# A change to a kernel

A Trainium2 kernel in raw Bass. Each change is traced through the code before it is run; then its result is given, and at the end why.

## The inputs

From the reference program:

~~~python
D_MODEL = 1024
BATCH = 1
SEQ = 512
DEPTH = 1
CHUNK = 64
Q_BLOCK = 128
EPS = 1e-6
DIFF_HEADS = 8
DIFF_DH = 64
DIFF_W = DIFF_HEADS * 2 * DIFF_DH
CH_HEADS = 8
CH_DH = 64
CH_W = CH_HEADS * CH_DH
CH_LEFT = 8
REL_CLIP = 128
PEER_HEADS = 8
PEER_NKEYS = 128
PEER_NEXP = PEER_NKEYS * PEER_NKEYS
PEER_DKEY = 128
PEER_TOPK = 16
PEER_BLOCK = 128
IN_SIZES = (DIFF_W, DIFF_W, DIFF_W, CH_W, CH_W, CH_W, D_MODEL, D_MODEL)
IN_COLS = sum(IN_SIZES)
IN_SPLITS = tuple(int(s) for s in np.cumsum(IN_SIZES)[:-1])
DEPTH_2 = 2
N_META = 16
N_MIXERS = 3
LEAD_PAD = (-N_META) % CHUNK
RMS_EPS = 1e-6
D_FF = 4 * D_MODEL
GDN_QK_HEADS = 8
GDN_V_HEADS = 16
GDN_HEAD_DIM = 128
GDN_CONV = 4
GDN_QK_DIM = GDN_QK_HEADS * GDN_HEAD_DIM
GDN_V_DIM = GDN_V_HEADS * GDN_HEAD_DIM
GDN_CONV_DIM = 2 * GDN_QK_DIM + GDN_V_DIM
GDN_IN = GDN_CONV_DIM + GDN_V_DIM + 2 * GDN_V_HEADS
MLSTM_HEADS = 8
MLSTM_QK_DIM = D_MODEL // 2
MLSTM_V_DIM = D_MODEL
MLSTM_DQK = MLSTM_QK_DIM // MLSTM_HEADS
def setup_inputs(seed=0):
    out = dict(first_inputs(seed))
    for name, value in second_inputs(seed + 1).items():
        if name != "x":
            out[name + "_2"] = value
    return out
def setup_inputs(seed=0):
    import zlib
    import numpy as np
    out = dict(_drawn_inputs(seed))
    spreads = {}
    factors = {'b_gate': 8.0,
     'diff_lk1': 2.774,
     'diff_lq2': 2.903,
     'diff_subln_w': 4.244,
     'chunk_rel_bias': 6.502,
     'norm2_w': 8.0,
     'peer_u': 2.943,
     'gdn_norm_2': 4.399,
     'mlstm_norm_2': 27.931,
     'ffn_norm_2': 3.299}
    for name, (base, spread) in spreads.items():
        noise = np.random.default_rng([zlib.crc32(name.encode()), seed]).standard_normal(out[name].shape)
        drawn = base * np.exp(spread * noise) if base else spread * noise
        out[name] = jnp.asarray(drawn.astype(out[name].dtype))
    for name, factor in factors.items():
        out[name] = (out[name] * factor).astype(out[name].dtype)
    return out
~~~

## The kernel

This version passes the check below. Parts that the changes do not touch are left out, as marked.

~~~python
from contextlib import ExitStack
import math
import numpy as np
import concourse.bass as bass
from concourse import mybir
ALU = mybir.AluOpType
ACT = mybir.ActivationFunctionType
F32 = mybir.dt.float32
F32R = mybir.dt.float32r
U32 = mybir.dt.uint32
AX = mybir.AxisListType.X
NEG = -1.0e30
# ... lines 13 to 18 stand in the diff
EARLY = 4
HALVES = [(0, 272), (272, 528)]
EXP_AND_LN = 6
LAM0 = 0.8 - 0.6
SHARED = dict(
    mdec="dec", mqk="kk", mvt="vtr", mkt="ktr", mo="so", msn="sn", if_mm="ba_mm", mdup_mm="dup_mm",
    mcum="cum", mdd="dd", mw="attn", mke="ke", mst="st", mog="og", mlp="lpd", mnum="r",
    mdup="dup", ml_exp="dec_exp", ml_in="gdn_in", mec="ec", mdd_exp="dd_exp", mbv="vd", mn="vn", mden="o",
    mz="gz", mrr="rr", mdupx="dupx", mddm="ddm", mqe="qe", mrz="rz", mrst="rst", if_w="ba_w", gwh="bah", gwl="bal")
SHARED.update(oh="xh", mh="xh", ogh="xh", mogh="xh", ol="xl", ml="xl", ogl="xl", mogl="xl", gmax="gsum", gsub="gsum")
SHARED["if"] = "ba"
SHARED.update(rows0="row0", rows1="row1", beta0="row2", beta1="row3", rows_out="g_out0", ecum="ba")
SHARED.update(dot="eq", rw="eq", rsum="eq", row_add="eq", list="eq", xt_mm="tk", row_tr="tk", xt="gexp", rgelu="gexp",
# ... lines 32 to 60 left out
    def wait_ge(self, name, *key):
        if self.q is None:
            return
        v = self.signals.value[name, key]
        sem = SHARED.get(name, name)
        if v > self.seen.get(sem, 0):
            self.q.wait_ge(self.signals.sem(sem), v)
            self.seen[sem] = v
# ... lines 69 to 131 left out
class Ring:
    def __init__(self, bufs, last=None, given=()):
        self.bufs, self.at, self.slot, self.before = bufs, {}, {}, {}
        self.free = [(j, tuple(given)) for j in range(len(bufs))]
        self.last = last
    def can(self, below=99):
        return any(j < below for j, _ in self.free)
    def take(self, key, below=99):
        assert self.can(below), ("no buffer has been given back", key)
        assert key not in self.at, key
        n = next(n for n, (j, _) in enumerate(self.free) if j < below)
        j, given = self.free.pop(n)
        self.at[key], self.slot[key], self.before[key] = self.bufs[j], j, given
        if self.last is not None:
            self.before[key] = self.last.get(self.bufs[j], ())
        return self.bufs[j]
    def place(self, key, buf, *given):
        self.at[key], self.before[key] = buf, given
    def give(self, key, *given):
        if key not in self.slot:
            return
        j = self.slot[key]
        self.free.append((j, given))
        if self.last is not None:
            self.last[self.bufs[j]] = given
# ... lines 157 to 160 left out
def weave(main, side):
    for k in side:
        for _ in range(k):
            next(main, None)
    for _ in main:
        pass
def merge(*streams):
    live = [[0, i, steps, n] for i, (steps, n) in enumerate(streams)]
    while live:
        live.sort(key=lambda s: (s[0] / s[3], s[1]))
        for s in live:
            k = next(s[2], None)
            if k is None:
                live.remove(s)
                break
            if k:
                s[0] += k
                break
        else:
            raise AssertionError("every stream waits")
def plan():
# ... lines 182 to 192 left out
    yield from (("u", j) for j in range(4 * AHEAD))
    for i in range(32 - AHEAD):
        f, c = 12 * i, 4 * (AHEAD + i)
# ... lines 196 to 199 left out
        if i < 31 - AHEAD:
            yield from (("u", c + 4 + j) for j in (0, 1))
        yield ("v", f + 8)
        if i < 31 - AHEAD:
# ... lines 204 to 206 left out
        for half in range(2):
# ... lines 208 to 239 left out
COLS = dict(norm1=(0, 8), norm2=(8, 8), final=(16, 8), attn0=(24, 8), attn1=(32, 8), ffn0=(40, 8), ffn1=(48, 8),
            bgate=(56, 16), conv=(72, 128), gdnn=(200, 1), mln=(201, 8), subln=(209, 1))
class Group:
    def __init__(self, ring, weights, x, width, needs, pieces):
        self.ring, self.weights, self.x, self.width, self.needs = ring, weights, x, width, needs
# ... lines 245 to 248 left out
def build(nc, X, out, scratch, scratch2, scratch3):
    ctx = ExitStack()
    with ctx:
# ... lines 252 to 274 left out
        def do(kind, *args):
            ORDER.append((kind, args))
# ... lines 277 to 280 left out
        def fence():
            do("fence", n_fence[0])
            n_fence[0] += 1
            return [("fence_" + e, n_fence[0] - 1) for e in ("pe", "dv", "ac", "po")]
# ... lines 285 to 290 left out
        def send():
            while todo and RAWR.can(room.get(todo[0][0], (RAW, 0))[0]):
                name, i = todo.pop(0)
# ... lines 294 to 298 left out
                arriving.append(n)
        def prepare(most=RAW):
            while most and arriving and WS.can(room.get(SLABS[arriving[0]].name, (0, SPLIT))[1]):
                n = arriving.pop(0)
# ... lines 303 to 305 left out
                s.lo = "po" if s.name == "u" and s.i < 4 * AHEAD else "dv"
                do("split", n)
                RAWR.give(n, ("w_lo_" + s.lo, n, 8 - s.parts))
                ready.append(n)
                send()
        def more_room(names, n_raw, n_ws, given, at):
# ... lines 312 to 316 left out
            for i in range(n_raw):
                RAWR.bufs.append(alloc("raw", 1024))
                RAWR.free.append((RAW + i, tuple(given)))
            for i in range(n_ws):
                WS.bufs.append(alloc2("w", 8, 128))
                WS.free.append((SPLIT + i, tuple(given)))
# ... lines 323 to 327 left out
        def slab(name, i):
# ... lines 329 to 331 left out
            n = ready.pop(0)
            assert (SLABS[n].name, SLABS[n].i) == (name, i), (SLABS[n].name, SLABS[n].i, name, i)
            return n
        def done_with(n, g):
            WS.give(n, ("dense", g))
            prepare()
        GROUPS = []
        def group(ring, weights, x, width, needs=None, pieces=None):
            g = len(GROUPS)
            ring.take(("g", g))
            GROUPS.append(Group(ring, weights, x, width, needs or (lambda k: ()), pieces or [len(weights)]))
            return g
        def dense(g):
            n = len(GROUPS[g].weights)
# ... lines 346 to 353 left out
        def dense_now(g):
            for _ in dense(g):
                pass
# ... lines 357 to 379 left out
        PD = banks(0, 1, 2)
        PA = banks(3, 4, 5, 6, 7)
# ... lines 382 to 404 left out
        def sums_begin(wname, halves, ring):
            for a, b in halves:
                key = (wname, a)
                SUMS.append(key)
                ring.take(key)
                RMS[key] = (ring, [H[:, k, a:b] for k in range(8)], b - a, 1.0 / 1024, ())
        def sums_part(wname, a, k, *need):
            key = (wname, a)
            SQ.take(("sq",) + key + (k,))
            SQ.give(("sq",) + key + (k,), ("ssum",) + key + (k,))
            do("rms_part", key, k, need)
# ... lines 416 to 438 left out
        OCH, OCL = alloc2("oc", 4, 512)
# ... lines 440 to 448 left out
        sums_begin("norm1", [(16, 528)], PD)
        for k in range(8):
            sums_part("norm1", 16, k, f"x_in{k // 2}", 0)
# ... lines 452 to 462 left out
        SC = Ring([alloc("sc", 8) for _ in range(12)])
        OO = Ring([alloc("oo", 512) for _ in range(1)])
        ATT_G = {}
        BR = {}
        TILES = [(u, i) for u in range(12) for i in range(4)]
        def of(h, l, a=0, b=512):
            return lambda k: (h[:, k, a:b], l[:, k, a:b])
        def first_unit():
            ns = [slab("w_att", kind) for kind in range(3)]
            for kind, r in enumerate((QT, KT, VT)):
                r.take(0)
                ATT_G[0, kind] = group(PD, by_slab(ns[kind]), of_x(16, 528), 512, lambda k: xn(16, k))
            VF.take(0)
            dense_together([ATT_G[0, kind] for kind in range(3)])
            for kind in range(3):
# ... lines 478 to 480 left out
                done_with(ns[kind], g)
        def proj_att(u):
            for kind in range(3):
# ... lines 484 to 488 left out
                g = ATT_G[u, kind] = group(PD, by_slab(n), of_x(16, 528), 512, lambda k: xn(16, k))
# ... lines 490 to 494 left out
                done_with(n, g)
                yield 1
        def values_as_rows(u):
            PA.take(("vt", u))
            do("att_vt", u)
            VF.give(u, ("vt", u))
            PA.give(("vt", u), ("v", u))
        def maps(u):
            return (0,) if u < 8 else (0, 1)
        def scores(u, i):
# ... lines 505 to 507 left out
            for m in range(2):
                PA.take(("sc", u, i, m))
                S1.take((u, i, m))
                SC.take((u, i, m))
                PA.give(("sc", u, i, m), ("biased", u, i, m))
# ... lines 513 to 531 left out
        def values(u, i):
            if i == 0:
                PA.take(("po", u))
            for m in maps(u):
                do("values", u, i, m)
# ... lines 537 to 551 left out
        def split_out(u):
            if u < 8:
                RT.give(("att", u), ("on", u))
            do("att_split", u)
            OO.give(u, ("ol", u))
        def attend(first, last):
            for j in range(first, last):
                done, rest = (TILES[x] if 0 <= x < 48 else None for x in (j - 2, j - 1))
                ended = TILES[j - 3][0] if 0 <= j - 3 < 48 and TILES[j - 3][1] == 3 else None
# ... lines 561 to 566 stand in the diff
                    transp(*done)
                    yield 1
                if j < 48:
                    do("exps", *TILES[j])
                if rest:
                    weigh(*rest)
                    yield 1
                if ended is not None and ended < 8:
                    do("rms_inv", ("att", ended))
                if done:
                    values(*done)
# ... lines 578 to 581 left out
        def gate(fb, n):
            s = slab("w_gate", 2 * fb + n)
            g = BR[fb, n] = group(PD, by_slab(s), of_x(16, 528), 512)
            yield from dense(g)
            done_with(s, g)
# ... lines 587 to 590 left out
        def branch_diff(fb):
            s = slab("w_bd", fb)
            g = BR[fb, 2] = group(PD, by_slab(s), of(ODH, ODL), 512)
            yield from dense(g)
            done_with(s, g)
            do("gated", fb, 0)
            given_back(g, "gated", fb, 0)
            yield 1
        def early_gates():
            for fb in range(EARLY):
                yield from gate(fb, 0)
# ... lines 602 to 614 stand in the diff
            if fb >= EARLY:
                for _ in gate(fb, 0):
                    pass
                for _ in branch_diff(fb):
                    pass
            for _ in gate(fb, 1):
                pass
            if fb % 2 == 0:
                sc = slab("w_bc", fb // 2)
            g = BR[fb, 3] = group(PD, [(sc, 4 * (fb % 2) + k) for k in range(4)], of(OCH, OCL), 512)
            dense_now(g)
            if fb % 2:
                done_with(sc, g)
            do("gated", fb, 1)
            given_back(g, "gated", fb, 1)
# ... lines 630 to 635 stand in the diff
            dense_now(g)
            done_with(s, g)
            do("resid", g, fb, 16, 528)
# ... lines 639 to 648 stand in the diff
        AF = Ring([alloc("af", NT) for _ in range(4)])
        xn2 = normed("norm2", [(16, 528)])
# ... lines 651 to 658 stand in the diff
                done_with(s, g)
                AF.take(j)
                do("spill", j)
                given_back(g, "gelu", j)
                AF.give(j, (f"spill{AF.slot[j]}", j))
                yield 1
        FS_FIRST = alloc("fs", 4, NT)
# ... lines 666 to 671 left out
        do("keys")
        WQ = {}
        for hs in ((0, 1, 2), (3,), (4,), (5,), (6,), (7,)):
            ss = [slab("w_q", h) for h in hs]
            for h, s in zip(hs, ss):
                WQ[h] = group(PD, by_slab(s), of_x(16, 528), 512, lambda k: xn2(16, k))
            dense_together([WQ[h] for h in hs])
            for h, s in zip(hs, ss):
                done_with(s, WQ[h])
                do("query", h)
                given_back(WQ[h], "query", h)
        SS = alloc("ss", 16, 128)
# ... lines 684 to 695 left out
        TK = alloc("tk", 3, 128)
# ... lines 697 to 700 left out
        g_done = (("g_out0", NT // 32 - 2), ("g_out1", NT // 32 - 1))
# ... lines 702 to 707 left out
        GJ = Ring([alloc("gj", NT // 32, 4, 32) for _ in range(2)])
        AA_BUFS = [alloc2("aa", 4, NT)]
# ... lines 710 to 720 left out
        AA_BUFS.append(alloc2("aa", 4, NT))
        FS = Ring([FS_FIRST, alloc("fs", 4, NT)])
# ... lines 723 to 734 left out
        def rows(first, last):
            ring, _ = row_of(first)
            ahead = len(ring.bufs) - 1
            for n in range(first, min(first + ahead, last)):
                ring.take(n)
                do("row", n)
            for n in range(first, last):
                if n + ahead < last:
# ... lines 743 to 745 left out
                if kind == "u":
                    do("row_dot", n, k)
                    if k % 16 == 15:
                        do("row_gelu", k // 16)
# ... lines 750 to 752 left out
                    do("row_sum", n, k)
                ring.give(n, used(n))
                yield 1
        rows_a = tuple(used(n) for n in range(ROWS_FIRST - 4, ROWS_FIRST))
        GJ.free = [(n, select_done + rows_a) for n in range(2)]
        AA.free = [(0, select_done + rows_a), (1, g_done)]
        FS.free = [(0, ()), (1, g_done)]
# ... lines 760 to 775 stand in the diff
                do("picked", tl)
                for s in range(2):
                    do("pick", tl, s)
                    yield 8
                if tl == 0:
# ... lines 781 to 794 stand in the diff
                for q8 in range(4):
                    G_MEM["o1"].take((tb, q8))
                    G_MEM["o2"].take((tb, q8))
                    for q in range(2):
                        PA.take(("oh", tb, q8, q))
                        PA.give(("oh", tb, q8, q), ("gb", tb, q8, q))
                    do("onehot", tb, q8)
                    next(more, None)
                    yield 5.5
                    G_MEM["o1"].give((tb, q8), ("ohmm", tb, q8, 1))
# ... lines 805 to 811 stand in the diff
            if g < AHEAD:
                FS.take(g)
                do("fetch", g)
        def weighted(g):
            AA.take(g)
            for j in range(5):
                if j < 4:
# ... lines 819 to 825 left out
        def neurons(g, js):
            if 0 in js:
                AA.take(g)
            for j in js:
                s = slab("u", g * 4 + j)
                d = NEUR[g * 4 + j] = group(PD, by_slab(s), of_x(A0, 528), NT)
                dense_now(d)
                AF.take((g, j))
                do("gelu", g, j)
                given_back(d, "gelu", g * 4 + j)
                done_with(s, d)
                for i in [j - 1] * (j > 0) + [3] * (j == 3):
                    do("low", AF.at[g, i], g, i)
                    AF.give((g, i), ("al", g, i))
# ... lines 840 to 847 stand in the diff
                                            lambda j: (("al", g, j),))
                    for _ in dense(d):
# ... lines 850 to 864 stand in the diff
        do("ba_load")
        more = rows(ROWS_FIRST, 256)
        def some(n):
            for _ in range(n):
                if next(more, None) is not None:
                    yield 1
        for n, g in enumerate(order):
            if n == 8:
                do("ba_split")
            if n + 2 < 32:
# ... lines 875 to 887 stand in the diff
            else:
                step, side = back(g), some(9)
                neurons(then, (0, 1))
                for x in range(8):
                    next(step)
                    if x % 2:
                        next(side, None)
                neurons(then, (2, 3))
                for _ in step:
                    next(side, None)
        sums_part("final", 16, 7, "resid", BACK[order[-1], 7])
        sums_end("final", [(16, 528)])
        fence()
        top[0] = base
        do("meta_in")
        sums_begin("attn0", HALVES, PA)
        for k in range(8):
            norm_block("final", 16, 528, k, to_h=True)
            for a, _ in HALVES:
                sums_part("attn0", a, k, "hn", "final", 16, k)
        sums_end("attn0", HALVES)
        def ffn(layer):
# ... lines 910 to 919 left out
            for half in range(2):
                for fbs in [(0, 1, 2)] + [(fb,) for fb in range(3, 16)]:
                    ss = [slab(f"up{layer}", 16 * half + fb) for fb in fbs]
                    for a, b in HALVES:
                        gs = [group(PD, by_slab(s), of_x(a, b), b - a, lambda k, a=a: xf(a, k)) for s in ss]
# ... lines 925 to 930 left out
                    for s, g in zip(ss, gs):
                        done_with(s, g)
                summing = half == 1 and layer == 0
                if summing:
                    sums_begin("attn1", HALVES, PD)
                for fb in range(8):
                    ws = [slab(f"down{layer}", 4 * fb + 2 * half + q) for q in range(2)]
                    for a, b in HALVES:
                        g = group(PA, by_slab(ws[0]) + by_slab(ws[1]), of(FH, FL, a, b), b - a,
                                  lambda k, a=a, half=half: (("fl", layer, half, k, a),))
                        dense_now(g)
                        do("resid", g, fb, a, b)
                        given_back(g, "resid", g)
                        if summing and (fb or a):
                            sums_part("attn1", *last)
                        last = (a, fb, "resid", g)
                    for s in ws:
                        done_with(s, g)
                if summing:
                    sums_part("attn1", *last)
# ... lines 951 to 955 left out
        def last_outputs(layer, names, xs, signal, ring):
            ws = [slab(*n) for n in names]
            key = f"ffn{layer}"
            oh, ol = xs
            sums_begin(key, HALVES, PA)
            behind = []
            for hf, (a, b) in enumerate(HALVES):
                for fb in range(8):
                    g = group(PD, [(w, fb) for w in ws],
                              lambda e, a=a, b=b: (oh[:, e, a:b], ol[:, e, a:b]), b - a,
                              lambda e, hf=hf: ((signal, names[0][1] // 2, e, hf),))
                    dense_now(g)
                    do("resid", g, fb, a, b)
                    given_back(g, "resid", g)
                    behind.append((a, fb, "resid", g))
                    if len(behind) > 2:
                        sums_part(key, *behind.pop(0))
# ... lines 973 to 980 left out
            for x in behind:
                sums_part(key, *x)
            for s in ws:
                done_with(s, g)
# ... lines 985 to 1009 left out
        QS = Ring([QK[:, i, :, :] for i in (1, 3)])
        KS = Ring([QK[:, i, :, :] for i in (0, 2, 4)])
        VD = Ring([alloc("vd", 9, 2, 64) for _ in range(3)])
        ZG = Ring([alloc("z", 2, 576)])
        OX = Ring([alloc2("og", 2, 528)])
# ... lines 1015 to 1079 left out
        def dense_gdn(t):
            later = []
            def step():
                for x in later:
                    x[0] -= 1
                while later and later[0][0] <= 0:
                    later.pop(0)[1]()
            def after(k, f):
                later.append([k, f])
# ... lines 1089 to 1109 left out
            for p, ns in ((t, (0, 1, 2, 3)), (t - 2, (4, 5))):
# ... lines 1111 to 1117 left out
                for n in ns:
# ... lines 1119 to 1123 left out
                    for hf, (a, b) in enumerate(HALVES):
                        g = PJ[p, n, hf] = group(PD, by_slab(s), of_x(a, b), b - a, lambda k, a=a: xa(a, k))
                        for _ in dense(g):
                            step()
# ... lines 1128 to 1142 left out
                        step()
                        yield 1
                    done_with(s, g)
            p = t - 3
            if 0 <= p < 7:
# ... lines 1148 to 1150 left out
                oh, ol = OX.at[p]
                for fb in range(8):
                    for a, b in HALVES:
                        g = group(PD, [(w, fb) for w in ws],
                                  lambda e, a=a, b=b: (oh[:, e, a:b], ol[:, e, a:b]), b - a,
                                  lambda e, p=p: (("ogl", p, e),))
                        for _ in dense(g):
                            step()
                            yield 1
                        do("resid", g, fb, a, b)
                        given_back(g, "resid", g)
                        step()
                        yield 1
                for s in ws:
                    done_with(s, g)
# ... lines 1166 to 1240 left out
        def scan_gdn(p):
            ST.take(p)
            for c in range(9):
                if c:
                    PA.take(("ks", p, c))
                    RC.take((p, c))
                    do("scan_r", p, c)
                    PA.give(("ks", p, c), ("r", p, c))
# ... lines 1249 to 1291 left out
        for t in range(10):
            streams = [(dense_gdn(t), 64 * (t < 8) + 32 * (2 <= t < 10) + 32 * (t > 2))]
            if t == 0:
                streams.append((gates_gdn(), 22))
            if 0 <= t - 1 < 8:
                streams.append((levels_gdn(t - 1), 37))
            if t > 1:
                streams.append((scans(t), 8 * (t > 2) + 26 * (t < 10)))
            merge(*streams)
# ... lines 1301 to 1310 left out
        fence()
# ... lines 1312 to 1370 left out
        def dense_ml(t):
            for p, ns in ((t, (0, 1, 2, 3)), (t - 1, (4, 5))):
# ... lines 1373 to 1382 left out
                if p == 0 and ns[0] == 0:
                    ss = [slab("w_ml", n) for n in range(3)]
                    for hf, (a, b) in enumerate(HALVES):
                        gs = [group(PD, by_slab(s), of_x(a, b), b - a, lambda k, a=a: xm(a, k)) for s in ss]
# ... lines 1387 to 1392 left out
                    for s, g in zip(ss, gs):
                        done_with(s, g)
                    ns = (3,)
                for n in ns:
                    s = slab("w_ml", 6 * p + n)
                    for hf, (a, b) in enumerate(HALVES):
                        g = MJ[p, n, hf] = group(PD, by_slab(s), of_x(a, b), b - a, lambda k, a=a: xm(a, k))
# ... lines 1400 to 1403 left out
                    done_with(s, g)
            p = t - 2
            if 0 <= p < 3:
# ... lines 1407 to 1409 left out
                oh, ol = OX1.at[p]
                for fb in range(8):
                    for a, b in HALVES:
                        g = group(PD, [(w, fb) for w in ws],
                                  lambda e, a=a, b=b: (oh[:, e, a:b], ol[:, e, a:b]), b - a,
                                  lambda e, p=p: (("mogl", p, e),))
                        yield from dense(g)
                        do("resid", g, fb, a, b)
                        given_back(g, "resid", g)
                        yield 1
                for s in ws:
                    done_with(s, g)
# ... lines 1422 to 1519 left out
        for t in range(5):
            streams = [(dense_ml(t), 64 * (t < 4) + 32 * (1 <= t < 5) + 32 * (t > 1))]
            if t == 0:
                streams.append((gates_ml(), 18))
            if t:
                streams.append((chains(t), 10 * (t > 1) + 26 * (t < 5)))
            merge(*streams)
# ... lines 1527 to 1556 left out
        def pe_program(pe):
            def fence(i):
                pe.drain().then_inc("fence_pe", i)
                for e in ENGINES[1:]:
                    pe.wait_ge("fence_" + e, i)
# ... lines 1562 to 1564 left out
            def dense(g, k):
                G = GROUPS[g]
# ... lines 1567 to 1569 left out
                n, ko = G.weights[k]
# ... lines 1571 to 1575 left out
                last = k == len(G.weights) - 1
                pe.mm(out, hi[:, ko, :], xh, k == 0, False)
                pe.mm(out, hi[:, ko, :], xl, False, False)
                i = pe.mm(out, lo[:, ko, :], xh, False, last)
                if last:
# ... lines 1581 to 1604 left out
            def scores(u, i):
                N = 128 * (i + 1)
                pe.wait_ge("qkv", u, 1)
                for m in range(2):
                    ps = PS[clear(pe, PA, ("sc", u, i, m))]
# ... lines 1610 to 1617 left out
            def values(u, i, m):
# ... lines 1619 to 1629 left out
            def key_scores(tl, s, hh):
                ps = PS[clear(pe, PA, ("ks", tl, s, hh))]
                pe.wait_ge("query", 7)
                pe.wait_ge("keys", 0)
                for h in range(4):
                    i = pe.mm(ps[:, h * 128:(h + 1) * 128],
                              QP[s * 64:s * 64 + 64, 4 * hh + h, tl * 128:(tl + 1) * 128],
                              KEY[s * 64:s * 64 + 64, 4 * hh + h, :])
                i.then_inc("ks", tl, s, hh)
            def x_rows(half):
                ps = PS[clear(pe, PA, ("xt", half))]
                for n in range(4):
                    k = 4 * half + n
                    pe.wait_ge("xl", "norm2", 16, k)
                    o = ps[:, n * 128:(n + 1) * 128]
                    pe.mm(o, XH[:, k, 16:A0].bitcast(F32), IDENT, True, False)
                    i = pe.mm(o, XL[:, k, 16:A0].bitcast(F32), IDENT, False, True)
                i.then_inc("xt_mm", half)
            def row_sums(half):
                ps = PS[clear(pe, PA, ("row_sums", half))]
                pe.wait_ge("rsum", 127)
                for n in range(4):
# ... lines 1652 to 1658 stand in the diff
                    i = pe.tr(ps[:, n * 128:(n + 1) * 128], TK[:, n, :], IDENT)
                i.then_inc("tk", tl)
            def onehot(tb, q8):
                pe.wait_ge("oh1", tb, q8)
                pe.wait_ge("oh2", tb, q8, 7)
                o1, o2 = G_MEM["o1"].at[tb, q8], G_MEM["o2"].at[tb, q8]
                for q in range(2):
# ... lines 1666 to 1687 left out
            def pair(p, g):
# ... lines 1689 to 1691 left out
                first, second = sorted((2 * KS.slot[p], 2 * QS.slot[p] + 1))
                for n in range(3):
                    i = pe.mm(ps[:, n * 128:(n + 1) * 128].rearrange("p (e i) -> p e i", e=2),
                              KD2[:, 3 * g + n, :], QK[:, first:second + 1:second - first, 3 * g + n, :])
# ... lines 1696 to 1729 left out
            def scan_r(p, c):
                ps = PS[clear(pe, PA, ("ks", p, c))]
# ... lines 1732 to 1808 left out
            def ml_scan(p, c):
# ... lines 1810 to 1814 left out
                    pe.wait_ge("mqe", p, g)
                    pe.wait_ge("mst", p, c - 1)
                bv, dd, ec = BV1.at[p][:, c, :], DD1.at[p][:, c, :], EC1.at[p][:, c, :]
                for x, o in ((bv, 0), (ONES, 128)):
                    i = pe.mm(ps[:, o:o + 128], x, dd, True, c == 0)
                    if c:
                        i = pe.mm(ps[:, o:o + 128], ST1.at[p, c][:, o:o + 128], ec, False, True)
# ... lines 1822 to 1828 stand in the diff
                ml_dup=ml_dup, ml_decay=ml_decay, ml_pairs=ml_pairs, ml_state=ml_state, ml_scan=ml_scan))
        def dv_program(dv):
            def fence(i):
                dv.drain().then_inc("fence_dv", i)
                for e in ("pe", "ac", "po"):
                    dv.wait_ge("fence_" + e, i)
            def constants():
# ... lines 1836 to 1860 left out
            def resid(g, fb, a, b):
                ps = PS[GROUPS[g].ring.at["g", g]][:, 0:b - a]
                dv.wait_ge("dense", g)
                dv.tt(H[:, fb, a:b], H[:, fb, a:b], ps, ALU.add).then_inc("resid", g)
# ... lines 1865 to 1875 left out
            def scores(u, i):
                N = 128 * (i + 1)
                for m in range(2):
                    ps = PS[PA.at["sc", u, i, m]][:, 0:N]
# ... lines 1880 to 1915 left out
            def att_split(u):
# ... lines 1917 to 1920 left out
                hi, lo = (ODH[:, u, :], ODL[:, u, :]) if u < 8 else (OCH[:, u - 8, :], OCL[:, u - 8, :])
                dv.wait_ge("oh", u)
                dv.tt(lo, o, hi.bitcast(F32), ALU.subtract).then_inc("ol", u)
            def gated(fb, n):
                g = BR[fb, 2 + n]
                dv.wait_ge("dense", g)
                dv.wait_ge("gate", fb, n)
                dv.tt(G1.at[fb, n], G1.at[fb, n], PS[PD.at["g", g]], ALU.mult).then_inc("gated", fb, n)
            def merge(fb):
                t = G1.at[fb, 0]
                dv.wait_ge("gated", fb, 1)
                dv.tt(t, t, G1.at[fb, 1], ALU.add).then_inc("merged", fb)
                dv.wait_ge("mh", fb)
                dv.tt(MGL[:, fb, :], t, MGH[:, fb, :].bitcast(F32), ALU.subtract).then_inc("ml", fb)
            def top16(tl, w):
                if w < 2:
                    dv.wait_ge("ss", tl, w, 1)
# ... lines 1938 to 1970 left out
            def pick(tl, s):
# ... lines 1972 to 1982 left out
                if tl:
                    dv.wait_ge(*(("tk", tl - 1) if tl > 1 else ("list", 1)))
# ... lines 1985 to 2000 left out
            def weights(tl):
                soft_weights(tl)
            def listed():
# ... lines 2004 to 2028 left out
            def row_sums(half):
                dv.wait_ge("row_tr", half)
                h = H[:, 4 * half:4 * half + 4, 16:A0]
                dv.tt(h, h, PS[PA.at["row_sums", half]].rearrange("p (k t) -> p k t", k=4), ALU.add).then_inc(
                    "row_add", half)
# ... lines 2034 to 2100 left out
            def l2(p, n):
                yc, r = YC.at[p, n], RT.at[p, n]
                dst = clear(dv, (QS, KS)[n], p)
                sc = 128.0 ** -0.5 if n == 0 else 1.0
                dv.wait_ge("rinv", "l2", p, n, 1)
                dv.wait_ge("gz", 16)
                dv.stt(dst[:, 0, 48:64], yc[:, 0:16], sc, r[:, 0:16], ALU.mult, ALU.mult).then_inc("qk", p, n, 0)
                dv.stt(dst[:, 1:9, :], yc[:, 16:528].rearrange("p (c i) -> p c i", i=64), sc,
# ... lines 2109 to 2158 left out
            def scan_r(p, c):
# ... lines 2160 to 2162 left out
                dv.stt(rc, PS[PA.at["ks", p, c]][:, 0:128], NBE[:, c, p:p + 1], flat_pair(VD.at[p])[:, c, :],
# ... lines 2164 to 2185 left out
            def gdn_split(p, e, hf):
                oh, ol = OX.at[p]
# ... lines 2188 to 2190 left out
                dv.tt(ol[:, e, a:b], ZG.at[p][:, e, 48 + a:48 + b], oh[:, e, a:b].bitcast(F32), ALU.subtract).then_inc(
# ... lines 2192 to 2256 left out
            def ml_split(p, e, hf):
                oh, ol = OX1.at[p]
# ... lines 2259 to 2261 left out
                dv.tt(ol[:, e, a:b], ZM.at[p][:, e, 48 + a:48 + b], oh[:, e, a:b].bitcast(F32), ALU.subtract).then_inc(
                    "mogl", *key)
            program(dv, dict(
                fence=fence, constants=constants, split=split, norm=norm, resid=resid, lam=lam, scores=scores,
                weigh=weigh, att_split=att_split, gated=gated, merge=merge, top16=top16, pairs=pairs, picked=picked,
                pick=pick, weights=weights, low=low, listed=listed, row_dot=row_dot, row_weight=row_weight,
                row_sum=row_sum, row_sums=row_sums, onehot=onehot, gelu=gelu, weighted=weighted,
# ... lines 2269 to 2274 left out
        def ac_program(ac):
            def fence(i):
                ac.drain().then_inc("fence_ac", i)
                for e in ("pe", "dv", "po"):
                    ac.wait_ge("fence_" + e, i)
# ... lines 2280 to 2335 left out
            def att_copy(u, kind):
# ... lines 2337 to 2339 left out
                ac.copy(b, PS[PD.at["g", g]]).then_inc("qkv", u, kind)
# ... lines 2341 to 2360 left out
            def att_split(u):
# ... lines 2362 to 2364 left out
                else:
                    ac.wait_ge("oo", u)
                    ac.copy(OCH[:, u - 8, :], OO.at[u]).then_inc("oh", u)
            def gate(fb, n):
                g = BR[fb, n]
                t = clear(ac, G1, (fb, n))
                ac.wait_ge("dense", g)
                ac.act(t, PS[PD.at["g", g]], ACT.Sigmoid, bias=col("bgate", 8 * n + fb)).then_inc("gate", fb, n)
            def merge(fb):
                ac.wait_ge("merged", fb)
                ac.copy(MGH[:, fb, :], G1.at[fb, 0]).then_inc("mh", fb)
            def keys():
                ac.dma(KEY, X["keys"].rearrange("p (k t) -> p k t", k=8)).then_inc("keys", 0)
            def query(h):
                g = WQ[h]
                ac.wait_ge("dense", g)
                ac.copy(QP[:, h, :], PS[PD.at["g", g]]).then_inc("query", h)
            def spill(j):
# ... lines 2383 to 2385 left out
                ac.act(f, PS[PD.at["g", g]][:, 0:NT], ACT.Gelu).then_inc("gelu", j)
                ac.wait_ge("gelu", j)
                ac.dma(scratch2[j], f).then_inc(f"spill{AF.slot[j]}", j)
            def key_scores(tl, s, hh):
                a0 = s * 8 + hh * 4
                if tl:
                    ac.wait_ge("top", tl - 1, s, 7)
                ac.wait_ge("ks", tl, s, hh)
                ac.copy(SS[:, a0:a0 + 4, :], PS[PA.at["ks", tl, s, hh]].rearrange("p (a b) -> p a b", a=4)).then_inc(
                    "ss", tl, s, hh)
            def listed():
                ac.wait_ge("gsub", 0)
                ac.act(TK[:, 2, :].rearrange("p (h k) -> p h k", h=8), CV, ACT.Exp).then_inc("gexp", 0)
            def x_rows(half):
                ac.wait_ge("xt_mm", half)
                ac.copy(XT[:, 512 * half:512 * half + 512], PS[PA.at["xt", half]]).then_inc("xt", half)
            def row_gelu(b):
                ac.wait_ge("dot", 16 * b + 15)
                c = slice(16 * b, 16 * b + 16)
                ac.act(GA[:, c], HID[:, c], ACT.Gelu).then_inc("rgelu", b)
# ... lines 2406 to 2412 stand in the diff
            def onehot(tb, q8):
                gb = clear(ac, G_MEM["gb"], tb)
                for q in range(2):
                    c0 = q8 * 8 + q * 4
                    ac.wait_ge("ohmm", tb, q8, q)
                    ac.copy(gb[:, :, c0:c0 + 4].rearrange("p b t -> p t b"),
                            PS[PA.at["oh", tb, q8, q]].rearrange("p (t b) -> p t b", t=4)).then_inc("gb", tb, q8, q)
            def g_out(tb):
                ac.wait_ge("gb", tb, 3, 1)
                ac.dma(scratch[:, :, tb, :].rearrange("g p x -> p g x"),
                       G_MEM["gb"].at[tb].rearrange("p (g j) t -> p g (j t)", g=32)).then_inc(f"g_out{tb % 2}", tb)
# ... lines 2424 to 2427 left out
            def gelu(g, j):
# ... lines 2429 to 2431 left out
                ac.act(f, PS[PD.at["g", d]][:, 0:NT], ACT.Gelu).then_inc("gelu", g * 4 + j)
# ... lines 2433 to 2435 left out
            def relu2(layer, half, fb, a, b, g):
                f = clear(ac, FTR[layer], (half, fb, a))[:, 0:b - a]
                ac.wait_ge("dense", g)
                ac.act(f, PS[PD.at["g", g]][:, 0:b - a], ACT.Relu).then_inc("relu", g)
# ... lines 2440 to 2487 left out
            def gdn_take(p, n, hf):
                g = PJ[p, n, hf]
                a, b = HALVES[hf]
                ps = PS[PD.at["g", g]][:, 0:b - a]
# ... lines 2492 to 2557 left out
            def ml_take(p, n, hf):
                g = MJ[p, n, hf]
                a, b = HALVES[hf]
                ps = PS[PD.at["g", g]][:, 0:b - a]
# ... lines 2562 to 2592 left out
                ac.copy(flat_pair(VD1.at[p])[:, c, :], ps[:, 0:128]).then_inc("mn", p, c)
                ac.act(den[:, c, :], ps[:, 128:256], ACT.Abs).then_inc("mden", p, c)
            def ml_split(p, e, hf):
                oh, _ = clear(ac, OX1, p)
                a, b = (0, 528) if hf is None else HALVES[hf]
                key = (p, e) if hf is None else (p, e, hf)
                ac.wait_ge("mog", p, 2 if hf is None else 1 + hf, 1)
                ac.copy(oh[:, e, a:b], ZM.at[p][:, e, 48 + a:48 + b]).then_inc("mogh", *key)
# ... lines 2601 to 2607 stand in the diff
                scan_v=scan_v, scan_s=scan_s, gdn_split=gdn_split,
                ml_load=ml_load, gw_split=gw_split, ml_if=ml_if, ml_softplus=ml_softplus, ml_dup=ml_dup, ml_exp=ml_exp,
                ml_take=ml_take, ml_decay=ml_decay, ml_pairs=ml_pairs, ml_scan=ml_scan, ml_split=ml_split))
        def po_program(po):
            def fence(i):
                po.drain().then_inc("fence_po", i)
                for e in ("pe", "dv", "ac"):
                    po.wait_ge("fence_" + e, i)
# ... lines 2616 to 2642 left out
            def g_written(f):
                for n in range(2):
                    po.wait_ge(f"g_out{n}", 6 + n)
                for n in range(4):
                    po.wait_ge(f"spill{n}", 4 * AHEAD - 4 + n)
# ... lines 2648 to 2719 left out
            def ml_dup(n):
                last = CUM1[:, :, 63:64].to_broadcast([8, 9, 64])
# ... lines 2722 to 2724 left out
                if n == 1:
                    po.tt(RR1[2], last, RR1[0], ALU.subtract).then_inc("mrr", 1)
                if n == 2:
                    po.tcopy(RR1[1], last).then_inc("mrr", 2)
# ... lines 2729 to 2746 left out
            program(po, dict(
                fence=fence, constants=constants, split=split, att_bias=att_bias, row=row,
                rows_in=rows_in, beta_in=beta_in, gdn_dup=gdn_dup, gdn_zero=gdn_zero, keys_twice=keys_twice, decay=decay, pair=pair, times_z=times_z,
                ml_dup=ml_dup, ml_zero=ml_zero, ml_decay=ml_decay))
        def sp_program(sp):
# ... lines 2752 to 2760 left out
            def fetch(g):
                fs = clear(sp, FS, g)
                for n in range(4):
                    sp.wait_ge(f"spill{n}", 4 * g + n)
                sp.dma(fs, scratch2[4 * g:4 * g + 4].rearrange("j p t -> p j t")).then_inc(f"fs{FS.slot[g]}", g)
            def store():
                sp.wait_ge("resid", len(GROUPS) - 1)
# ... lines 2768 to 2786 left out
def kernel(**inputs):
    import concourse.bacc as bacc
    from concourse.bass_utils import run_bass_kernel_spmd as run
    I = {k: np.asarray(v) for k, v in inputs.items()}
# ... lines 2791 to 2820 left out
    order = [x for h in range(8) for x in (h, 8 + h, 16 + h)] + [x for h in range(4) for x in (24 + h, 28 + h, 32 + h)]
    arr["w_att"] = w[order]
# ... lines 2823 to 2827 left out
    arr["keys"] = c(I["peer_keys"][0].transpose(1, 3, 0, 2)).reshape(128, 1024)
# ... lines 2829 to 2848 left out
    scratch = nc.dram_tensor("scratch", (32, 128, NT // 32, 128), F32, kind="Internal").ap()
    scratch2 = nc.dram_tensor("scratch2", (4 * AHEAD, 128, NT), F32, kind="Internal").ap()
# ... lines 2851 to 2855 left out
~~~

## The check

Each version is built for the chip and then run in the instruction-level simulator with its race detector on. The run must end, and the outputs must be finite and agree with the reference within bounds. A version can fail by a data race, a semaphore race, a deadlock, NaN or inf, wrong values, a read of memory that it has not written, or a refusal by the build. The simulator fills memory that was never written with NaN and refuses most reads of bytes that still belong to an earlier tile.

## Change 1, to the kernel above

~~~diff
--- before.py
+++ after.py
@@ -13,6 +13,7 @@
 RAW = 3
 SPLIT = 3
 AHEAD = 24
+HELD = 6
 NROW = 128
 A0, NT = 16 + NROW, 512 - NROW
 ROWS_FIRST = 48
@@ -561,6 +562,8 @@
                 if j < 48:
                     scores(*TILES[j])
                     yield 1
+                    if TILES[j][1] == 0:
+                        values_as_rows(TILES[j][0])
                 if ended is not None and ended < 8:
                     sums_of(ended)
                 if done:
@@ -602,13 +605,10 @@
                 yield from branch_diff(fb)
         for t in range(12):
             if t:
-                values_as_rows(t - 1)
                 merge((proj_att(t), 24), (attend(4 * t - 4, 4 * t), 17))
             else:
                 first_unit()
-        values_as_rows(11)
         merge((early_gates(), 16 * EARLY), (attend(44, 51), 22))
-        fence()
         top[0] = att_base
         MGH, MGL = alloc2("mg", 8, 512)
         for fb in range(8):
@@ -630,6 +630,7 @@
             do("merge", fb)
             G1.give((fb, 0), ("ml", fb))
             G1.give((fb, 1), ("merged", fb))
+        behind = []
         for fb in range(8):
             s = slab("w_out", fb)
             g = BR[fb, 4] = group(PD, by_slab(s), of(MGH, MGL), 512, lambda k: (("ml", k),))
@@ -639,10 +640,11 @@
             given_back(g, "resid", g)
             if fb == 0:
                 sums_begin("norm2", [(16, 528)], PA)
-            else:
-                sums_part("norm2", 16, fb - 1, "resid", last)
-            last = g
-        sums_part("norm2", 16, 7, "resid", last)
+            behind.append((fb, "resid", g))
+            if fb > 1:
+                sums_part("norm2", 16, *behind.pop(0))
+        for x in behind:
+            sums_part("norm2", 16, *x)
         sums_end("norm2", [(16, 528)])
         fence()
         top[0] = base
@@ -651,8 +653,8 @@
         TT_ = alloc("tt", 3, NT)
         IDX, GT, HID, GA = (alloc(n, 128) for n in ("idx", "gt", "hid", "ga"))
         NEUR = {}
-        def neurons_ahead():
-            for j in range(4 * AHEAD):
+        def neurons_ahead(first, last):
+            for j in range(first, last):
                 s = slab("u", j)
                 g = NEUR[j] = group(PD, by_slab(s), of_x(A0, 528), NT)
                 yield from dense(g)
@@ -760,16 +762,26 @@
         ROWS_B.free = [(n, (select_done if n == 0 else g_done) + rows_a) for n in range(8)]
         BACK = {}
         def select():
+            def scores_of(tl, s):
+                for hh in range(2):
+                    PA.take(("ks", tl, s, hh))
+                    do("key_scores", tl, s, hh)
+                    PA.give(("ks", tl, s, hh), ("ss", tl, s, hh))
+            def weights_out(tl):
+                PA.take(("tk", tl))
+                do("weights_out", tl)
+                PA.give(("tk", tl), ("tt", tl))
+            for s in range(2):
+                scores_of(0, s)
+                yield 1
             for tl in range(4):
                 for s in range(2):
-                    for hh in range(2):
-                        PA.take(("ks", tl, s, hh))
-                        do("key_scores", tl, s, hh)
-                        PA.give(("ks", tl, s, hh), ("ss", tl, s, hh))
-                        yield 0.5
-                for s in range(2):
                     do("top16", tl, s)
+                    if tl > 1 and s == 0:
+                        weights_out(tl - 1)
                     yield 11
+                    if tl < 3:
+                        scores_of(tl + 1, s)
                 do("pairs", tl)
                 do("top16", tl, 2)
                 yield 19
@@ -781,14 +793,13 @@
                     do("listed")
                     yield 2
                     continue
-                PA.take(("tk", tl))
                 do("weights", tl)
-                PA.give(("tk", tl), ("tt", tl))
                 yield 2
             for half in range(2):
                 PA.take(("xt", half))
                 do("x_rows", half)
                 PA.give(("xt", half), ("xt", half))
+            weights_out(3)
             more = rows(0, ROWS_FIRST)
             for tb in range(NT // 32):
                 G_MEM["gb"].take(tb)
@@ -805,7 +816,7 @@
                     G_MEM["o2"].give((tb, q8), ("ohmm", tb, q8, 1))
                 do("g_out", tb)
                 G_MEM["gb"].give(tb, (f"g_out{tb % 2}", tb))
-        merge((neurons_ahead(), 36 * AHEAD), (select(), 4 * 61 + NT // 8 * 5.5 + 25))
+        merge((neurons_ahead(0, 4 * AHEAD - HELD), 9 * (4 * AHEAD - HELD)), (select(), 4 * 61 + NT // 8 * 5.5 + 25))
         def load(g):
             GJ.take(g)
             do("g_load", g)
@@ -840,8 +851,17 @@
             if 3 in js:
                 GJ.give(g, ("aw", g, 3))
         def back(g):
+            last = g == order[-1]
             for q in range(4):
                 s = slab("v", 4 * g + q)
+                if last and q == 2:
+                    for half in range(2):
+                        PA.take(("row_sums", half))
+                        do("row_sums", half)
+                        PA.give(("row_sums", half), ("row_add", half))
+                    sums_begin("final", [(16, 528)], PD)
+                    for db in range(3):
+                        sums_part("final", 16, db, "row_add", 0)
                 for db in (2 * q, 2 * q + 1):
                     d = BACK[g, db] = group(PA, [(s, 4 * (db % 2) + j) for j in range(4)],
                                             lambda j: (AA.at[g][0][:, j, :], AA.at[g][1][:, j, :]), NT,
@@ -850,15 +870,15 @@
                         yield 1
                     do("resid", d, db, A0, 528)
                     given_back(d, "resid", d)
-                    if g == order[-1]:
-                        if not db:
-                            sums_begin("final", [(16, 528)], PD)
-                        else:
-                            sums_part("final", 16, db - 1, "resid", BACK[g, db - 1])
+                    if last and db > 3:
+                        sums_part("final", 16, db - 1, "resid", BACK[g, db - 1])
+                    if db % 2:
+                        done_with(s, d)
                     yield 1
-                done_with(s, d)
             AA.give(g, ("dense", d))
         order = [x for i in range(32 - AHEAD) for x in (AHEAD + i, 3 * i, 3 * i + 1, 3 * i + 2)]
+        for _ in neurons_ahead(4 * AHEAD - HELD, 4 * AHEAD):
+            pass
         load(order[0])
         load(order[1])
         neurons(order[0], (0, 1, 2, 3))
@@ -875,13 +895,12 @@
                 load(order[n + 2])
             then = order[n + 1] if n < 31 else None
             if then is None:
+                step = back(g)
+                for _ in range(12):
+                    next(step)
                 for _ in some(256):
                     pass
-                for half in range(2):
-                    PA.take(("row_sums", half))
-                    do("row_sums", half)
-                    PA.give(("row_sums", half), ("row_add", half))
-                for _ in back(g):
+                for _ in step:
                     pass
             elif then < AHEAD:
                 merge((back(g), 40), (weighted(then), 44), (some(6), 6))
@@ -1652,7 +1671,7 @@
                     k = 4 * half + n
                     i = pe.tr(ps[:, n * 128:(n + 1) * 128], ACC[:, k * 128:(k + 1) * 128], IDENT)
                 i.then_inc("row_tr", half)
-            def weights(tl):
+            def weights_out(tl):
                 ps = PS[clear(pe, PA, ("tk", tl))]
                 pe.wait_ge("gw", tl)
                 for n in range(3):
@@ -1822,7 +1841,7 @@
                 i.then_inc("mo", p, c)
             program(pe, dict(
                 fence=fence, constants=constants, dense=dense, rms_sum=rms_sum, rms_total=rms_total, rms_part=rms_part, att_vt=att_vt, scores=scores, transp=transp,
-                values=values, key_scores=key_scores, weights=weights, x_rows=x_rows, row_sums=row_sums,
+                values=values, key_scores=key_scores, weights_out=weights_out, x_rows=x_rows, row_sums=row_sums,
                 onehot=onehot, ba=ba,
                 gdn_dup=gdn_dup, pair=pair, keys_out=keys_out,
                 level_x=level_x, level_t=level_t, scan_r=scan_r, scan_v=scan_v, scan_s=scan_s, ml_if=ml_if,
@@ -2406,7 +2425,10 @@
             def weights(tl):
                 ac.wait_ge("gsub", tl)
                 ac.wait_ge("gw", tl - 1)
+                if tl > 1:
+                    ac.wait_ge("tk", tl - 1)
                 ac.act(TK[:, 2, :].rearrange("p (h k) -> p h k", h=8), CV, ACT.Exp).then_inc("gexp", tl)
+            def weights_out(tl):
                 ac.wait_ge("tk", tl)
                 ac.copy(TT_[:, :, tl * 128 - NROW:(tl + 1) * 128 - NROW],
                         PS[PA.at["tk", tl]][:, 0:384].rearrange("p (a b) -> p a b", a=3)).then_inc("tt", tl)
@@ -2601,7 +2623,7 @@
             program(ac, dict(
                 fence=fence, constants=constants, split=split, rms_sum=rms_sum, rms_squares=rms_squares, rms_part=rms_part, rms_inv=rms_inv, norm=norm, x_load=x_load, meta_in=meta_in, lam=lam, att_copy=att_copy,
                 att_vt=att_vt, exps=exps, transp=transp, att_out=att_out, att_split=att_split, gate=gate,
-                merge=merge, keys=keys, query=query, spill=spill, key_scores=key_scores, weights=weights, listed=listed, x_rows=x_rows, row_gelu=row_gelu, g_out=g_out,
+                merge=merge, keys=keys, query=query, spill=spill, key_scores=key_scores, weights=weights, weights_out=weights_out, listed=listed, x_rows=x_rows, row_gelu=row_gelu, g_out=g_out,
                 onehot=onehot, gelu=gelu, weighted=weighted, relu2=relu2,
                 gdn_load=gdn_load, ba_load=ba_load, gw_load=gw_load, ba_split=ba_split, ba=ba, gdn_softplus=gdn_softplus, gdn_dup=gdn_dup,
                 gdn_exp=gdn_exp, gdn_take=gdn_take, conv_v=conv_v, conv_qk=conv_qk, decay=decay, rows_out=rows_out,
~~~

### Trace

1. Hunks, in order.
 - `HELD = 6`: a constant.
 - `attend`: `values_as_rows(u)` now runs after the scores of tile (u,0); it touches PA, VF and the V rows.
 - Outer attention loop: both old `values_as_rows` calls go, and so does `fence()` before `top[0] = att_base`.
 - w_out loop: norm2 partial sums lag by two through `behind`.
 - `neurons_ahead(first, last)`: 90 slabs in the merge, six after it.
 - `select`: key scores one tile ahead; `weights_out` is split off (TK, TT_, PA, `tk`, `tt`).
 - `back`: `done_with` moves earlier; the last group takes `row_sums` at q == 2 and starts the final sums there.
 - Last iteration: 12 steps of `back` precede the remaining rows.
 - PE and ac program tables: `weights_out` is registered; ac `weights` gains a `tk` wait.

2. `values_as_rows` moved. For t = 1 the old order was vt(0), then attend(0,4); now it is scores(0,0), a yield, vt(0). Does the V write overtake values of the previous unit? At j = 4 the values of tiles 2 and 3 (unit 0) are still to be issued. The old call before attend(4,8) saw the same pending tiles, because values trail by two. `values` for the new unit begins at j = 6, after vt(1) in every queue. At t = 12 attend(44,51) does vt(11) at j = 44. For j ≥ 48 the new test sits under `if j < 48`, so no index leaves TILES.

3. VF. Does `proj_att(t)` take VF before vt(t-1) gives it back? proj handles kinds 0, 1, 2 with seven dense yields and one more each, so kind 2 comes after 16 steps. vt(t-1) comes at attend's second step, progress 1/17. It is given well before. PA has five banks; scores and vt give their banks in the same call, and `po` holds one, so `take` finds a bank.

4. Fence removed, the write side. MGH/MGL overlay the attention area. The first write is ac `merge`: `ac.wait_ge("merged", fb)`. `merged` follows `gated(fb,1)` on dv, which waits `dense` of BR[0,3], which follows every attention matmul on PE (matmuls complete in program order, as the Trainium skill's TensorE page states). dv's own attention work stands earlier in its queue, which the skill's PSUM page calls strict FIFO; ac's own stands ahead of `gate` (0,1) on ac, on which `gated(0,1)` waits before `merged`. That overlay is ordered; Pool's attention use is in lines left out.

5. Fence removed, the read side. BR[0,3] is `group(PD, ..., of(OCH, OCL), 512)` without `needs`. Unit 11 writes OCH[:,3,:] on ac (`oh`) and OCL[:,3,:] on dv (`ol`). Which wait carries `ol` 11 to PE now? No direct one is printed. Indirect carriers are the bank clears and the weight split's low part, which dv makes for w_bc (`s.lo` is "dv").

6. Those carriers, with numbers. Early groups rotate through three PD banks: gate0 A, bd0 B, gate1 C, bd1 A, gate2 B, bd2 C, gate3 A, bd3 B, then gate(0,1) C and BR[0,3] A. So clears give gated(2,0) and gate(3,0). The slab for w_bc 0 comes three after gate 3; with three WS buffers its split is issued when gate 3's slab is given back, and dense must wait for that dv low half.

7. Where does att_split(11) stand in dv's order? `merge` weighs early_gates 64 and attend 22. Visible yields of attend(44,51): 4 scores, 6 transp, 5 weigh, so 15. At 15/22 early_gates is near step 44 of 64, inside bd2. Then gated(2,0) and the w_bc split both follow att_split on dv, and dv waited `oh` 11 first; that orders both halves. Extra yields in the left-out lines of attend could push att_split near step 56, close to gate 3's `done_with`. The visible lines put it earlier; the exact place is in lines left out, so this remains the open risk.

8. norm2 lag. fb = 0 queues 0; fb = 2 pops 0; fb = 7 pops 5; the tail does 6 and 7. Eight parts, each with its own `resid`. `sums_begin` is at fb 0, ahead of the first part.

9. Key scores ahead. SS row a0 = 8s + 4hh. `scores_of(1,0)` follows top16(0,0), and ac waits `("top", tl - 1, s, 7)`, that is top(0,0,7), before overwriting that half. Half 1 likewise. The sequence of `ks` and `ss` keys is unchanged, and tl = 3 issues none further.

10. weights_out. It runs for 1 at tl = 2, 2 at tl = 3, and 3 after x_rows. Could TK be overwritten before its transpose? dv `pick(2)` waits `tk` 1, whose PE work was issued at top16(2,0): no cycle. ac `weights(2)` writes TK[:,2] and now waits `("tk", tl - 1)`, which `weights_out(1)`, ahead of it on ac, waits too. PE waits `gw`. `tk`, shared with xt_mm and row_tr, is raised by PE alone: tk1, tk2, xt0, xt1, tk3. `gexp`/`xt` remain on ac. The new name is in both tables.

11. Held neurons. Slabs 90 to 95 run before `load`, so `fetch(23)` finds spills 92 to 95 already issued. AF has four slots in rotation, so j % 4 still matches the `spill{n}` name. The order of u slabs is unchanged.

12. Last `back`. Each db takes four steps, so 12 steps end with db 2; rows finish, db 3 follows, and row_sums comes after step 16. row_add writes columns 16:A0 and resid A0:528: disjoint. Parts 0 to 2 wait row_add 0, which stands behind resid 0 to 3 on dv. Part 3 is issued after them; resid 4 stands behind row_add 1, so parts 4 to 7 are covered. db 4 to 7 issue 3 to 6, and 7 follows outside: eight parts. `done_with` at odd db comes after both uses of the slab.

13. Weighing. Where the lines are printed, every changed buffer closes on a wait except OCH/OCL of unit 11, which rests on dv order through gated(2,0) and the w_bc low split. If that order failed, a data race would come first. The visible counts favour the ordered case, so a pass is the forecast, with that read the riskiest access and the dv-made low half of w_bc the line that closes it.

Verdict before the run: it passes the check (chance of passing: 62 in 100).

### Result

The version failed with a data race.

~~~text
RaceCondition: Single-core race (core 0)
READ(och_25_73) without proper synchronization with prior op WRITE(och_25_73) which is Activation instruction #333, but this READ is only synchronized with Activation instructions through #330.
Prior Instruction I-37139 : ACT Activation wait:S[s_oo]>=12 out=[dt.float32r@och_25_73_set+1536:[[2048, 128], [1, 512]]] in=[dt.float32@oo_68_116_set:[[512, 128], [1, 512]], 0, 1, 0] func=ActivationFunctionType.Copy  update:S[s_xh]++1
Current Instruction I-3587 :  PE Matmult out=[dt.float32@bank1_set:[[512, 128], [1, 512]]] in=[dt.float32r@och_25_73_set+1536:[[2048, 128], [1, 512]], dt.float32r@wh_4_52_set+384:[[1024, 128], [1, 128]]] start_tensor_calc=False stop_tensor_calc=False tile_size=(128, 128) tile_position=(0, 0) 
~~~

## Trying a fix

Step 5 names the missing wait; step 7's ordering fails. `och_25_73_set+1536` is `OCH[:,3,:]`, written for unit 11 by Activation #333; PE I-3587, with weight offset 384, knows Activation only through #330. `BR[fb, 3]` needs `ol`: dv waits `oh` before raising it, so one wait covers both halves.

~~~diff
--- before.py
+++ after.py
@@ -622,5 +622,6 @@
             if fb % 2 == 0:
                 sc = slab("w_bc", fb // 2)
-            g = BR[fb, 3] = group(PD, [(sc, 4 * (fb % 2) + k) for k in range(4)], of(OCH, OCL), 512)
+            g = BR[fb, 3] = group(PD, [(sc, 4 * (fb % 2) + k) for k in range(4)], of(OCH, OCL), 512,
+                                  lambda k: (("ol", 8 + k),))
             dense_now(g)
             if fb % 2:
~~~

Weight block k reads unit 8 + k, so its wait covers exactly that `OCH` and `OCL` row, and the removed fence stays out. All units' `att_split` calls precede this group in program order, so no cycle arises. No space is added. The remaining risk is a later fault that the race hid, in the `MGH` overlay, the split `weights_out` or the held neurons; their printed waits appear to close. Chance of passing: 82 in 100.

The patched version passed the check.

The pass bears out the missing order; the patched version was not run on a chip. It is a cure: PE now waits on the last writer of each row, and the fence stays out. The lines in which PE's `dense` waits on `needs`, and Pool's attention work under the `MGH` overlay, are left out; for both the pass in the simulator is the only evidence. It gives up only PE running ahead of `ol` at this group. `branch_diff` also takes `of(ODH, ODL)` without `needs`; this run met no race there. No run tested the change's other hunks alone.

## Why change 1 failed

Before the change, `fence()` protected this read: PE drained and then waited for `"fence_" + e` of each `e` in `ENGINES[1:]` before the merge phase began. The deciding rule is in the Trainium skill's architecture overview: engines run in parallel, and semaphores alone order one against another. Without that wait, a chip can read the row too early (not run there).

The trace in hindsight. Step 5 printed the decisive fact, that the group has no `needs`. Step 7 then talked it away with the carriers that step 6 lists.

Step 7 says "At 15/22 early_gates is near step 44" and takes this as the place of att_split(11). In `attend(44, 51)`, `ended` reaches tile 47 at j = 50, the last trip, so all 15 visible yields come before the split if its call, in left-out lines, goes by `ended`. But 15 disagrees with the printed weight 22. If 22 is the real total, which rests on left-out lines, the split comes near the end of `early_gates`.

By step 6's own rotation, PE had waited for gated(2,0) before BR[0,3], and it also needs the dv low half of w_bc. Had both followed att_split on dv, as step 7 claims, either would have carried `oh` 11. The message shows that neither did; likely both preceded att_split.

Step 13 let that estimate of `merge` pacing stand in for a wait.

To carry over. When a fence is removed, name for each later access that conflicts with another engine's earlier one the wait, direct or through other engines, that orders the two. A carrier's place in a queue counts when the order of the calls is known, not when it is estimated from the pacing of interleaved streams, least of all when the counted yields disagree with the printed weight.
